# A change to a kernel

A Trainium2 kernel in Tile. Each change is traced through the code before it is run; then its result is given, and at the end why.

## The inputs

From the reference program:

~~~python
D_MODEL = 1024
BATCH = 1
SEQ = 1024
DEPTH = 1
HEAD_DIM = 64
RWKV_HEADS = 8
RWKV_WIDTH = RWKV_HEADS * HEAD_DIM
ATT_HEADS = 8
ATT_WIDTH = ATT_HEADS * HEAD_DIM
IDX_HEADS = 8
IDX_DIM = 64
DECAY_RANK = 64
AAA_RANK = 64
GATE_RANK = 128
MAX_TOPK = 256
Q_BLOCK = 128
ROPE_THETA = 10000.0
D_FF = ((8 * D_MODEL // 3 + 255) // 256) * 256
NORM_EPS = 1e-6
LNX_EPS = 64e-5
RWKV_COLS = 3 * RWKV_WIDTH + DECAY_RANK + AAA_RANK + GATE_RANK
ATT_COLS = 3 * ATT_WIDTH
IDX_COLS = IDX_HEADS * IDX_DIM + IDX_DIM + IDX_HEADS
GATE_COLS = 2 * D_MODEL
IN_COLS = RWKV_COLS + ATT_COLS + IDX_COLS + GATE_COLS
kernel_name = "hybrid_rwkv7_dsa_gated_block"
_drawn_inputs = setup_inputs
def setup_inputs(seed: int = 0) -> dict:
    key = jax.random.key(seed)
    ks = jax.random.split(key, 24)
    nrm = lambda k, shape, s: jax.random.normal(k, shape, jnp.float32) * s
    return {
        "x": jax.random.normal(ks[0], (BATCH, SEQ, D_MODEL), jnp.float32),
        "norm1_g": 1.0 + nrm(ks[1], (D_MODEL,), 0.05),
        "w_in": nrm(ks[2], (D_MODEL, IN_COLS), D_MODEL ** -0.5),
        "tshift_mu": jax.random.uniform(ks[3], (RWKV_COLS,), jnp.float32),
        "w_decay_up": nrm(ks[4], (DECAY_RANK, RWKV_WIDTH), 0.5 * DECAY_RANK ** -0.5),
        "w0": nrm(ks[5], (RWKV_WIDTH,), 0.5),
        "a_up": nrm(ks[6], (AAA_RANK, RWKV_WIDTH), 0.5 * AAA_RANK ** -0.5),
        "a0": nrm(ks[7], (RWKV_WIDTH,), 0.5),
        "g_up": nrm(ks[8], (GATE_RANK, RWKV_WIDTH), GATE_RANK ** -0.5),
        "k_k": 0.85 + nrm(ks[9], (RWKV_WIDTH,), 0.05),
        "k_a": 1.0 + nrm(ks[10], (RWKV_WIDTH,), 0.05),
        "r_k": nrm(ks[11], (RWKV_HEADS, HEAD_DIM), 0.1),
        "lnx_g": 1.0 + nrm(ks[12], (RWKV_WIDTH,), 0.05),
        "lnx_b": nrm(ks[13], (RWKV_WIDTH,), 0.01),
        "w_o_rwkv": nrm(ks[14], (RWKV_WIDTH, D_MODEL), RWKV_WIDTH ** -0.5),
        "w_o_att": nrm(ks[15], (ATT_WIDTH, D_MODEL), ATT_WIDTH ** -0.5),
        "w_out": nrm(ks[16], (D_MODEL, D_MODEL), D_MODEL ** -0.5),
        "norm2_g": 1.0 + nrm(ks[17], (D_MODEL,), 0.05),
        "w_ffn_in": nrm(ks[18], (D_MODEL, 2 * D_FF), D_MODEL ** -0.5),
        "w_ffn_out": nrm(ks[19], (D_FF, D_MODEL), D_FF ** -0.5),
        "normf_g": 1.0 + nrm(ks[20], (D_MODEL,), 0.05),
    }
def setup_inputs(seed=0):
    import zlib
    import numpy as np
    out = dict(_drawn_inputs(seed))
    spreads = {}
    factors = {'w_decay_up': 2.862, 'k_k': 50.771, 'k_a': 2.728, 'lnx_g': 3.531, 'lnx_b': 25.071}
    for name, (base, spread) in spreads.items():
        noise = np.random.default_rng([zlib.crc32(name.encode()), seed]).standard_normal(out[name].shape)
        drawn = base * np.exp(spread * noise) if base else spread * noise
        out[name] = __import__('jax').numpy.asarray(drawn.astype(out[name].dtype))
    for name, factor in factors.items():
        out[name] = (out[name] * factor).astype(out[name].dtype)
    return out
~~~

## The kernel

This version passes the check below. Parts that the changes do not touch are left out, as marked.

~~~python
import math
from collections import deque
from contextlib import ExitStack, nullcontext
import numpy as np
import concourse.bass as bass
import concourse.tile as tile
from concourse import mybir
from concourse._compat import with_exitstack
F32 = mybir.dt.float32
F32R = mybir.dt.float32r
BF16 = mybir.dt.bfloat16
I32 = mybir.dt.int32
# ... lines 13 to 20 left out
HT = 512
NFF = 22
GROUPS = [(0, 8), (8, 8), (16, 6)]
BLOCKED = range(3, 16)
HB = HT // 2
# ... lines 26 to 38 left out
def block_kernel(ctx: ExitStack, tc: tile.TileContext, ins: dict, outT: bass.AP, outR: bass.AP, stop=None, dbg=None):
    nc = tc.nc
    V, A, G, T, SY = nc.vector, nc.scalar, nc.gpsimd, nc.tensor, nc.sync
    cp = ctx.enter_context(tc.tile_pool(name="cp", bufs=1))
    wp = ctx.enter_context(tc.tile_pool(name="wp", bufs=2))
    tp = ctx.enter_context(tc.tile_pool(name="tp", bufs=4))
    dp = ctx.enter_context(tc.tile_pool(name="dp", bufs=1, space=bass.MemoryType.DRAM))
# ... lines 46 to 52 left out
    G.dma_start(kc, ins["consts"][:, 0:2, :])
# ... lines 54 to 62 left out
    widx = cp.tile([128, 8, 8], F32, name="widx")
    halo = cp.tile([128, 14], F32, name="halo")
    smp = ctx.enter_context(tc.tile_pool(name="smp", bufs=1, side="right"))
    smp.tile([128, 48], F32, name="edge")
    def scratch(name, shape):
        return [dp.tile(shape, F32, name=f"{name}{h}") for h in range(2)]
    d_rw = {ct: dp.tile([n, 128, S], F32, name=f"d_rw{ct}")
            for ct, n in ((CT_R, 4), (CT_K, 4), (CT_V, 4), (CT_WA, 1), (CT_GD, 1))}
    d_q = scratch("d_q", [2, 8, 64, HT])
    d_k = scratch("d_k", [4, 4, 64, HT])
    d_v = scratch("d_v", [4, 128, HT])
    d_iq = scratch("d_iq", [2, 8, 64, HT])
    d_ik = scratch("d_ik", [2, 64, HT])
    d_g = scratch("d_g", [16, 128, HT])
# ... lines 77 to 82 stand in the diff
    d_bs = [dp.tile([2, 4, 256], F32, name=f"d_bs{q}") for q in range(4)]
    d_n = [dp.tile([64, 32, 32], F32, name=f"d_n{q}") for q in range(4)]
    d_w = [dp.tile([64, 32, 32], F32, name=f"d_w{q}") for q in range(4)]
    def acc():
        return psA.tile([128, HT], F32, tag="acc", name="acc")
    def mix():
        return psM.tile([128, HT], F32, tag="mix", name="mix")
    def tmp():
        return tp.tile([128, HT], F32, tag="tmp", name="tmp")
    def split(hi, lo, x):
        A.activation(hi, x, AF.Copy)
        V.tensor_tensor(lo, x, hi.bitcast(F32), op=ALU.subtract)
    owed = []
    def pay():
        while owed:
            hi, lo, x = owed.pop()
            V.tensor_tensor(lo, x, hi.bitcast(F32), op=ALU.subtract)
    wq = [SY]
    def raw_weights(src, nk=8):
        st = wp.tile([128, nk, 128], F32, tag="wst", name="wst", bufs=3)
        wq[0].dma_start(st, src)
        return st
    def weights(src, nk=8, rush=True, st=None, pool=None):
        with tc.high_priority() if rush else nullcontext():
            if st is None:
                st = raw_weights(src, nk)
            hi, lo = ((pool or wp).tile([128, nk, 128], F32R, tag=tag, name=tag, bufs=8 if pool else None)
                      for tag in ("whi", "wlo"))
            split(hi, lo, st)
        return hi, lo
    def mm3(ps, w, act, nk=8, wk=0, ak=0, tok=None):
        whi, wlo = w
        ahi, alo = act
        tok = slice(0, HT) if tok is None else tok
# ... lines 117 to 125 left out
    def mm3_last(pss, ws, act, nk, tok=slice(0, HT), within=False):
# ... lines 127 to 146 left out
    def pump(n):
        credit[0] += n
        while credit[0] > 0 and fill:
            try:
                credit[0] -= abs(next(fill[0]))
            except StopIteration:
                fill.popleft()
        if not fill:
            credit[0] = 0
    beside, left = [None], [None]
    def ticks(n, m):
        for i in range(m):
            pump(n * (i + 1) // m - n * i // m)
            next(beside[0], None)
    def run(*gens):
        for g in gens:
            for _ in g:
                pass
    def run_over(gen):
        for n in gen:
            if n < 0:
                pump(-n)
    def blend(a, b, n, m):
        a, b = iter(a), iter(b)
        while a is not None or b is not None:
            for _ in range(n):
                if a is not None:
                    y = next(a, None)
# ... lines 175 to 178 left out
            for _ in range(m):
                if b is not None:
                    y = next(b, None)
# ... lines 182 to 185 left out
    def act_tiles(pool, tag, tags=None):
        hi, lo = ((tags or (f"{tag}hi", f"{tag}lo"))[i] for i in range(2))
        return (pool.tile([128, 8, HT], F32R, tag=hi, name=f"{tag}hi"),
                pool.tile([128, 8, HT], F32R, tag=lo, name=f"{tag}lo"))
    def opened(side, name, **kw):
        stack = ExitStack()
        return stack, stack.enter_context(tc.tile_pool(name=name, bufs=1, side=side, reuse_waits="tile", **kw))
    class Rms:
        def __init__(self, h, tok=slice(0, HT)):
# ... lines 195 to 204 left out
        def columns(self, rs2=None):
# ... lines 206 to 213 left out
            G.tensor_tensor(rs2[:, :n], rs[:, :n], mhalf[:, :n], op=ALU.pow)
# ... lines 215 to 226 left out
    def gsplit(hi, lo, x, gcol):
        g = par[:, gcol:gcol + 1]
        A.activation(hi, x, AF.Copy, scale=g)
        V.scalar_tensor_tensor(lo, x, g, hi.bitcast(F32), op0=ALU.mult, op1=ALU.subtract)
    def load_x(half, h, js):
        src = ins["xT"][:, half * HT:(half + 1) * HT].rearrange("(k p) t -> p k t", p=128)
        for j in js:
            SY.dma_start(h[:, j, :], src[:, j, :])
    rows = [None, None]
    def proj(ct, us, out, off=0):
        w = weights(ins["w_in"][ct])
        for half, u in enumerate(us):
            ps = acc()
            o = off if half == 0 else 0
            yield from mm3(ps[:, :HT - o], w, u, tok=slice(o, HT))
# ... lines 242 to 247 left out
        V.tensor_tensor(y, x, rows[half], op=ALU.mult)
        A.activation(s, y, AF.Copy, scale=omu[:, ct:ct + 1])
# ... lines 250 to 256 left out
    def proj_rwkv(us, pj, groups):
        for g0, n in groups:
            for j in range(n):
                st = stage(pj)
                yield from proj(g0 + j, us, lambda half, ps: shifted(st, half, g0 + j, ps))
                if g0 in (CT_R, CT_K, CT_V) and j % 2:
                    d, t = (swapped(x) for x in (d_rw[g0][j], st.rearrange("p h t -> p (h t)")))
                    for i in range(2):
                        SY.dma_start(d[:, :, i, :], t[:, :, 1 - i, :])
                else:
                    SY.dma_start(d_rw[g0][j], st.rearrange("p h t -> p (h t)"))
    def rope_a(cs, ps, half, off=0, scale=1.0):
# ... lines 269 to 273 left out
    def rope_b(cs, ps, ab, pj, dst, half, off=0, scale=1.0):
        n, t0 = HT - off, half * HT + off
        for i, op in ((1, ALU.subtract), (0, ALU.add)):
# ... lines 277 to 281 left out
            for rows_, d in dst:
                SY.dma_start(d[:, :, :, off:].rearrange("i h (p s) t -> s (h p) i t", s=2)[1 - i],
                             st[rows_, :, :n].bitcast(F32))
    def proj_rope(ct, us, pj, cs, dst, scale=1.0, off=0, acc=acc):
        wa, wb = weights(ins["w_in"][ct]), weights(ins["w_in"][ct + 1])
        for half, u in enumerate(us):
            o = off if half == 0 else 0
            ps = acc()
            yield from mm3(ps[:, :HT - o], wa, u, tok=slice(o, HT))
            ab = rope_a(cs, ps, half, o, scale)
            ps = acc()
            yield from mm3(ps[:, :HT - o], wb, u, tok=slice(o, HT))
            rope_b(cs, ps, ab, pj, dst(half), half, o, scale)
    def rope_one(cs, x, half):
        c = slice(half * HT, (half + 1) * HT)
# ... lines 297 to 303 left out
    def first(us, xp, pj, cp2, cs):
        hs = [xp[half].tile([128, 8, HT], F32, tag=f"h{half}", name="h") for half in range(2)]
        order = [(0, 0), 0, 1, (1, 0), 2, 3, (0, 1), 4, (1, 1), 5, 6, 7]
        sts = [wp.tile([128, 8, 128], F32, tag="wst", name="wst", bufs=3) for _ in range(2)]
        for x in order:
            if isinstance(x, int):
                load_x(0, hs[0], (x,))
            else:
                c = slice(4 * x[1], 4 * x[1] + 4)
                SY.dma_start(sts[x[0]][:, c], ins["w_in"][(CT_IK, CT_WA)[x[0]]][:, c])
        load_x(1, hs[1], range(8))
        SY.dma_start(cs, ins["rope"])
        ws = [tuple(wp.tile([128, 8, 128], F32R, tag=tag, name=tag) for tag in ("whi", "wlo")) for _ in range(2)]
# ... lines 317 to 319 left out
        for _ in range(9):
            T.matmul(warm[:, 0:128], zero, zero, start=True, stop=True)
        for half, h in enumerate(hs):
            for x in order:
                if isinstance(x, int):
                    gsplit(us[half][0][:, x, :], us[half][1][:, x, :], h[:, x, :], P_N1 + x)
                elif half == 0:
                    c = slice(4 * x[1], 4 * x[1] + 4)
# ... lines 328 to 332 left out
                    tc.keep_in_program_order(V.tensor_tensor(wlo[:, c], st[:, c], whi[:, c].bitcast(F32), op=ALU.subtract))
            sqs.append(Rms(h))
# ... lines 335 to 338 left out
            for i, k in ((0, 0), (0, 1), (1, 0), (1, 1), *((i, k) for k in range(2, 8) for i in range(2))):
                whi, wlo = ws[i]
                for n, (w, u) in enumerate(((whi, uhi), (wlo, uhi), (whi, ulo))):
                    T.matmul(pss[i], w[:, k, :], u[:, k, :], start=k == n == 0, stop=k == 7 and n == 2)
            raw = cp2.tile([128, HT], F32, tag=f"raw{half}", name="raw")
            A.activation(raw, pss[0], AF.Copy)
            wa = cp2.tile([128, HT], F32, tag=f"wa{half}", name="wa")
            A.activation(wa, pss[1], AF.Copy)
            raws.append((raw, wa))
# ... lines 348 to 352 left out
        def shift():
# ... lines 354 to 356 left out
            SY.dma_start(d_rw[CT_WA][0], st.rearrange("p h t -> p (h t)"))
        def rest():
            for half in range(2):
# ... lines 360 to 362 left out
                for i in range(2):
                    SY.dma_start(d_ik[half].rearrange("c (p s) t -> s p c t", s=2)[i],
                                 kst[32 * i:32 * i + 32, :, :].bitcast(F32))
        return sqs, scale, rest, shift, raws
    def proj_iq(us, pj, cs, between, sqs, scale, rest, shift, raws):
# ... lines 368 to 371 left out
        yield from mm3(psa[0][:, :HT - off], wa, us[0], tok=slice(off, HT))
# ... lines 373 to 375 left out
        for half, o in enumerate((off, 0)):
# ... lines 377 to 383 left out
        for half in range(2):
# ... lines 385 to 392 left out
    def proj_v(us, pj):
# ... lines 394 to 404 left out
        for j in range(4):
            def out(half, ps):
                if len(prev) > 1:
                    flip(*prev.pop(0))
                raw = tmp()
# ... lines 410 to 454 left out
    def rwkv(half, p, consts, ready=None, settled=None):
# ... lines 456 to 458 left out
        for q in range(2 * half, 2 * half + 2):
            c0 = q % 2 * 256
            def load(tag, ct, n):
                t = p.tile([128, n, 256], F32, tag=tag, name=tag)
                (G if q == 0 else SY).dma_start(t, d_rw[ct][:, :, q * 256:(q + 1) * 256].rearrange("c p t -> p c t"))
                return t
# ... lines 465 to 503 left out
            def sums(x):
# ... lines 505 to 662 left out
            both = [(h, pa, 64 - 64 * pa, 64 * pa) for h in range(8) for pa in range(2)]
# ... lines 664 to 714 left out
            for pr in range(2):
                yb = p.tile([128, 2, 512], F32, tag=("P", "x6")[pr], name="yb")
                yc, y2 = yb[:, 0, :], yb[:, 1, :]
                for pa in range(2):
                    c = 2 * pr + pa
                    at = [(pa ^ x, 64 - 64 * (pa ^ x), 64 * (pa ^ x)) for x in range(2)]
# ... lines 721 to 791 left out
    def masks(bp, p):
        caus = p.tile([128, 128], F32, name="caus")
        bias, kept = {}, {}
        for b in range(8):
            n = (b + 1) * 128
            if b in LATE:
                kept[b] = bp.tile([128, n], F32, name=f"kept{b}")
# ... lines 799 to 841 left out
        V.tensor_scalar(t, si, 31, 0x7fffffff, op0=ALU.arith_shift_right, op1=ALU.bitwise_and)
        V.tensor_tensor(si, si, t, op=ALU.bitwise_xor)
# ... lines 844 to 876 left out
        V.tensor_tensor(top, z, sgn, op=ALU.mult)
# ... lines 878 to 886 left out
        V.tensor_scalar(z, sgn, 32767.5, None, op0=ALU.mult)
# ... lines 888 to 890 left out
        V.tensor_tensor(low, z, sgn, op=ALU.mult)
# ... lines 892 to 906 left out
    def attend(half, p, bias):
        blocks, nk = blocks_of[half], (half + 1) * HT
        def load(hp, behind=None):
            eng = G
            k = p.tile([128, 2, 2, nk], F32R, tag="k", name="k", bufs=2)
            if behind is not None:
                for h in range(half + 1):
                    G.tensor_copy(k[:, 0, 0, h * HT:h * HT + 2], behind)
            for h in range(half + 1):
                for e in range(2):
                    eng.dma_start(k[64 * e:64 * e + 64, :, :, h * HT:(h + 1) * HT].rearrange("p i g t -> p (i g) t")
                                  .bitcast(F32), d_k[h][hp].rearrange("c p t -> p c t"))
            v = p.tile([128, nk // 128, 128], F32, tag="v", name="v", bufs=2)
            for h in range(half + 1):
                eng.dma_start(v[:, 4 * h:4 * h + 4, :],
                              d_v[h][:, :, hp * 128:(hp + 1) * 128].rearrange("t p c -> p t c"))
            return k, [], v
# ... lines 924 to 938 left out
        def load_q(hp, part):
            q = p.tile([128, 2, 256], F32R, tag="q", name="q", bufs=2 + 2 * half)
            for i in range(2):
                G.dma_start(q[64 * i:64 * i + 64, :, :].bitcast(F32),
                            d_q[half][i, 2 * hp:2 * hp + 2, :, part * 256:part * 256 + 256].rearrange("g p t -> p g t"))
            kqv[hp][1].append(q)
        def logits(hp, bi, e, kqv, sm):
# ... lines 946 to 951 left out
            for ci, (c, w) in enumerate(pieces(n)):
# ... lines 953 to 961 left out
        def logits3(bi, kqv, sm):
            k, q, v = kqv
            b = blocks[bi]
            n, toks = (b + 1) * 128, slice(bi * 128, bi * 128 + 128)
            Ls = [p.tile([128, nk], F32, tag="L", name="L", bufs=4) for _ in range(2)]
            mxs = [smp.tile([128, 2], F32, tag="mx", name="mx", bufs=4) for _ in range(2)]
            parts = [(ci, slice(c, c + w), e, mix()[:, :w]) for ci, (c, w) in enumerate(pieces(n)) for e in range(2)]
            for ci in range(0, len(parts), 2):
                for x, (i, j) in enumerate(((0, 0), (1, 0), (0, 1))):
                    for _, cols, e, ps in parts[ci:ci + 2]:
                        r = slice(64 * e, 64 * e + 64)
                        T.matmul(ps, q[r, i, toks], k[r, j, cols], start=x == 0, stop=x == 2)
            for ci, cols, e, ps in parts:
# ... lines 975 to 981 left out
        def turn(bi, L):
            b, pts = blocks[bi], []
            for c in range(0, b + 1, 4):
# ... lines 985 to 990 left out
                pts.append(pt)
# ... lines 992 to 1002 left out
        def close2(ri, py, hp):
# ... lines 1004 to 1017 left out
            SY.dma_start(d_s[hp].rearrange("e (b t) -> (e b) t", b=4), rt[0:8, 0:128])
            return None, y
        def close3(x, hp):
            rb = tmp()
            for e in range(2):
                SY.dma_start(rb[64 * e:64 * e + 64, :], d_s[hp][e].partition_broadcast(64))
            return rb, x[1]
        def close4(x, hp):
            rb, y = x
            V.tensor_tensor(rb, y, rb, op=ALU.mult)
            SY.dma_start(d_yb[half][hp], rb)
        def close(closing):
            step, hp, x = closing.pop()
            if step == 2:
                closing.append((3 if half else 4, hp, close2(x, pys[hp], hp)))
            elif step == 3:
                closing.append((4, hp, close3(x, hp)))
            else:
                close4(x, hp)
# ... lines 1037 to 1039 left out
        for i in range(len(units) + 2 if half else 0):
# ... lines 1041 to 1049 left out
            if i >= 2:
# ... lines 1051 to 1053 left out
                values(bi2, ptss.pop(i - 2), kqv[hp2], pys[hp2])
# ... lines 1055 to 1057 left out
            if i >= 2:
                if bi2 == 3:
                    closing.append((2, hp2, ri))
                elif closing:
                    close(closing)
            if 0 <= i - 1 < len(units):
                ptss[i - 1] = []
                for e in range(2):
                    ptss[i - 1].append(turn(units[i - 1][1], Ls[i - 1][e]))
                    yield (5, 6)[e]
                    if e == 0 and i >= 2 and bi2 == 3:
                        close(closing)
        for i in range(0 if half else len(units) + 2):
            if i < len(units):
                hp, bi = units[i]
                if i == 0:
                    kqv[hp] = load(hp)
                    load_q(hp, 0)
                    load_q(hp, 1)
                if bi == 2 and hp < 3:
                    kqv[hp + 1] = load(hp + 1, sms[hp][:, 0, :] if half else None)
# ... lines 1079 to 1083 left out
            for e in range(2):
                if i < len(units):
                    Ls[i].append(logits(hp, bi, e, kqv[hp], sms[hp]))
                    yield 5 if half else (bi + 3) // 2
                if 0 <= i - 1 < len(units):
                    ptss.setdefault(i - 1, []).append(turn(units[i - 1][1], Ls[i - 1][e]))
                    yield 4 if half else (units[i - 1][1] + 3) // 2
            if i >= 2:
# ... lines 1092 to 1094 left out
                values(bi2, ptss.pop(i - 2), kqv[hp2], pys[hp2])
# ... lines 1096 to 1098 left out
                if bi2 == 3:
                    closing.append((2, hp2, ri))
                elif closing:
                    close(closing)
        while closing:
            yield -6
            close(closing)
    def merge(half, zp, zs):
        yt = yhi, ylo = act_tiles(zp, "y", ("s0", "s1"))
        mt = act_tiles(zp, "m", ("s2", "s3"))
        for j in range(8):
            SY.dma_start(ylo[:, j, :].bitcast(F32), (d_ya if j < 4 else d_yb)[half][j % 4])
        def gates(d):
            ga, gb = tmp(), tmp()
            SY.dma_start(ga, d_g[half][d])
            SY.dma_start(gb, d_g[half][8 + d])
# ... lines 1115 to 1120 left out
        ahead = [weights(ins["w_o"][d]) for d in range(2)] if half == 0 else []
        for d in range(8):
            w = ahead[d] if d < len(ahead) else weights(ins["w_o"][d])
# ... lines 1124 to 1131 left out
            with tc.high_priority() if pb else nullcontext():
# ... lines 1133 to 1141 left out
            V.scalar_tensor_tensor(mt[1][:, d, :], ga, 0.5, mt[0][:, d, :].bitcast(F32), op0=ALU.mult,
                                   op1=ALU.subtract)
        yield -10
        h = zp.tile([128, 8, HT], F32, tag="s0", name="h")
        load_x(half, h, range(8))
        sq = Rms(h)
        zt = zhi, zlo = act_tiles(zp, "z", ("s1", "s3")) if half == 0 else (None, None)
# ... lines 1149 to 1152 left out
        for d in range(8):
# ... lines 1154 to 1159 left out
            if half == 0:
                A.activation(zhi[:, d, :], h[:, d, :], AF.Copy, scale=par[:, P_N2 + d:P_N2 + d + 1])
            SY.dma_start(d_h[half][d], h[:, d, :])
            sq.add(d)
        if half == 1:
            zs.append(sq)
            return
        for d in range(8):
            V.scalar_tensor_tensor(zlo[:, d, :], h[:, d, :], par[:, P_N2 + d:P_N2 + d + 1],
                                   zhi[:, d, :].bitcast(F32), op0=ALU.mult, op1=ALU.subtract)
        zs.extend((zt, sq))
    def mm3_two(pss, w, act):
        (whi, wlo), (ahi, alo) = w, act
        for terms in (((whi, ahi), (wlo, ahi)), ((whi, alo),)):
            for j, ps in enumerate(pss):
# ... lines 1175 to 1179 left out
    def mm3_late(pss, ws, act):
        ahi, alo = act
        for ks in (range(7), range(7, 8)):
            for ps, (whi, wlo) in zip(pss, ws):
# ... lines 1184 to 1187 left out
        for ps, (whi, _) in zip(pss, ws):
# ... lines 1189 to 1191 left out
    def ffn_in(f, zs, gi):
        z, sq = zs[:2]
        g0, gn = GROUPS[gi]
        for j in range(gn):
            pg, pu = acc(), acc()
            src = [ins["w_ffn_in"][2 * (g0 + j) + i] for i in range(2)]
            if gi == j == 0:
                ws = [weights(x) for x in src]
                first_ = mm3_late([pg, pu], ws, z)
                for i, n in enumerate(first_):
# ... lines 1202 to 1204 left out
                zs.append(sq.row())
                yield 4
            else:
                yield from mm3(pg, weights(src[0]), z)
                yield from mm3(pu, weights(src[1]), z)
# ... lines 1210 to 1215 left out
            left[0] = V.tensor_tensor(t, t, x, op=ALU.mult)
            pay()
            if gi == 0 and j == 2:
                A.activation(f[0][:, j, :], t, AF.Copy)
                owed.append((f[0][:, j, :], f[1][:, j, :], t))
            else:
                split(f[0][:, j, :], f[1][:, j, :], t)
    def ffn_out(half, f, gi):
        gn = GROUPS[gi][1]
        pay()
        src, dst = d_h[half], d_h[half]
        if half == 0:
            src, dst = (d_r if gi else d_h[0]), d_r
        def w(d):
            return weights(ins["w_fo0"][gi, d], gn)
        pss = [acc() for _ in range(2)]
# ... lines 1232 to 1244 stand in the diff
            self.xs = xs
        def __getitem__(self, at):
            return self.xs[at[1]][:, at[2]]
    def out_first(h, f, sqs):
        gn = GROUPS[-1][1]
        sqs.append(Rms(h))
        for d in range(8):
            G.dma_start(h[:, d, :], d_r[d])
        def w(d):
            return weights(ins["w_fo1"][d], gn)
        pss = [acc()]
        yield from mm3_last(pss, [w(0)], f, gn)
        for d in range(8):
            if d < len(pss):
                ps = pss[d]
            else:
                ps = acc()
                yield from mm3(ps, w(d), f, nk=gn)
            V.tensor_tensor(h[:, d, :], h[:, d, :], ps, op=ALU.add)
            sqs[0].add(d)
    def norm_out(half, sq, shared=(), stores=None, held=()):
# ... lines 1266 to 1275 left out
        for k in [*shared, *(k for k in range(8) if k not in (*shared, *held)), *held]:
# ... lines 1277 to 1279 left out
            if k in shared:
                G.tensor_tensor(u, u, row, op=ALU.mult)
# ... lines 1282 to 1284 left out
            if k in shared:
                stores.append((dst, u))
            else:
                SY.dma_start(dst, u)
    def finish_out(half, zp, f, beside):
        gn, n = GROUPS[-1][1], HT - 128
        tok, last = slice(0, n), slice(n, HT)
        h = zp.tile([128, 8, HT], F32, tag="s1", name="h")
        for d in range(8):
            G.dma_start(h[:, d, :], d_h[half][d])
        with tc.tile_pool(name="wf", bufs=1, side="left", reuse_waits="tile") as wf:
            whi, wlo = (wf.tile([128, 8, gn, 128], F32R, name=f"wf{i}") for i in range(2))
# ... lines 1297 to 1299 left out
            G.dma_start(grow, ins["normf"].partition_broadcast(128))
            def w(d):
                with tc.high_priority():
                    split(whi[:, d], wlo[:, d], raw_weights(ins["w_fo1"][d], gn))
                return whi[:, d], wlo[:, d]
            sq = Rms(h, tok)
            pss = [acc()[:, :n] for _ in range(3)]
            run(mm3_last(pss, [w(d) for d in range(3)], f, gn, tok))
            for d in range(8):
                if d < 3:
                    ps = pss[d]
                else:
                    ps = acc()[:, :n]
                    run(mm3(ps, w(d), f, nk=gn, tok=tok))
                V.tensor_tensor(h[:, d, tok], h[:, d, tok], ps, op=ALU.add)
                sq.add(d)
                if d in (2, 3, 4):
                    next(beside, None)
# ... lines 1318 to 1325 left out
            next(before)
            for g, (c, m) in enumerate(((0, 4), (4, 2), (6, 2))):
                cols = slice(c * 128, (c + m) * 128)
                ps = acc()[:, :m * 128]
                for k in range(gn):
                    for a, b in ((f[0], whi), (f[1], whi), (f[0], wlo)):
                        T.matmul(ps, a[:, k, last], b[:, c:c + m, k, :], start=k == 0 and a is f[0] and b is whi,
                                 stop=k == gn - 1 and b is wlo)
# ... lines 1334 to 1336 left out
                    if (g, k) in ((0, 2), (1, 3)):
                        next(before, None)
                x, sum_ = tmp()[:, :m * 128], ss[:, g:g + 1]
                if g < 2:
                    with tc.high_priority():
                        V.tensor_tensor(hT[:, cols], hT[:, cols], ps, op=ALU.add)
                    A.activation(x, hT[:, cols], AF.Square, accum_out=sum_)
                    with tc.high_priority():
# ... lines 1345 to 1350 left out
            total = V.tensor_scalar(sum_, sum_, 1.0 / D, ss[:, 1:2], op0=ALU.mult, op1=ALU.add)
            with tc.issue_after(total.ins):
                next(before, None)
            rs = ss[:, 3:4]
            G.tensor_tensor(rs, sum_, mhalf[:, 0:1], op=ALU.pow)
            A.activation(out[:, 0:512], hT[:, 0:512], AF.Copy, scale=rs)
            A.dma_start(outR[:, 0:512], out[:, 0:512])
            V.scalar_tensor_tensor(out[:, cols], ps, rs, grow[:, cols], op0=ALU.mult, op1=ALU.mult)
            V.tensor_scalar(out[:, 512:768], hT[:, 512:768], rs, None, op0=ALU.mult)
            SY.dma_start(outR[:, 512:1024], out[:, 512:1024])
    def ffn(zp, zs):
        for gi in range(len(GROUPS) - 1):
            f = act_tiles(zp, "f", ("s2", "s0"))
# ... lines 1364 to 1374 stand in the diff
        b = {(r, c): h[:, 4 * r:4 * r + 4, HB * c:HB * c + HB] for r in range(2) for c in range(2)}
        ts = {i: tuple(op.tile([128, 4, HB], F32R, name=f"t{i}{n}") for n in ("hi", "lo")) for i in range(1, 5)}
        def steps():
            for k in range(8):
                V.scalar_tensor_tensor(h[:, k, :], h[:, k, :], par[:, P_N2 + k:P_N2 + k + 1], row,
                                       op0=ALU.mult, op1=ALU.mult)
                G.dma_start(d_z[1][k], h[:, k, :])
                split(zhi[:, k, :], zlo[:, k, :], h[:, k, :])
                yield
            x, y = b[0, 0], b[0, 1]
            V.tensor_tensor(x, x, y, op=ALU.subtract)
            split(*ts[1], x)
            yield
            V.tensor_tensor(y, b[1, 1], y, op=ALU.subtract)
            for i, o in ((2, b[1, 1]), (4, b[1, 0])):
                V.scalar_tensor_tensor(x, x, -1.0, o, op0=ALU.mult, op1=ALU.subtract)
                split(*ts[i], x)
                yield
            split(*ts[3], y)
            yield
        return z, ts, steps()
    def product(ps, w, a, opens=False):
        (whi, wlo), (ahi, alo) = w, a
        for k in range(4):
            T.matmul(ps, whi[:, k, :], ahi[:, k, :], start=opens and k == 0, stop=False, skip_group_check=True)
# ... lines 1400 to 1406 stand in the diff
            raw = wr[0].tile([128, 4, 4, 128], F32, tag="raw", name="raw", bufs=2)
            def steps():
                g, u = (raw_weights(ins["w_ffn_in"][2 * J + i]) for i in range(2))
                for i, a, b in ((0, u[:, 0:4], u[:, 4:8]), (3, g[:, 0:4], u[:, 0:4])):
                    V.tensor_tensor(raw[:, i], a, b, op=ALU.add)
                    yield
                V.tensor_tensor(raw[:, 1], raw[:, 0], g[:, 0:4], op=ALU.add)
                V.tensor_tensor(raw[:, 2], raw[:, 1], g[:, 4:8], op=ALU.add)
                yield
                for i in (0, 2):
                    split(hi[:, i:i + 2], lo[:, i:i + 2], raw[:, i:i + 2])
                    yield
                gs = weights(None, st=g, rush=False)
                yield
                split(hi[:, 4], lo[:, 4], u[:, 4:8])
                w = [tuple(x[:, 4 * i:4 * i + 4] for x in gs) for i in range(2)]
                out.extend(w + [(hi[:, i], lo[:, i]) for i in range(5)])
                while True:
                    yield
            return steps()
        ready, nxt, prev = {}, [iter(())], []
        def other(J):
            if J in BLOCKED:
                ready[J] = []
                nxt[0] = prepare(J, ready[J])
            else:
                nxt[0] = iter(())
        def last_block():
            x, w, m5, t, j, f = prev.pop()
            product(x, w, ts[4])
# ... lines 1437 to 1439 left out
        def pair(J, j, f, ends):
            a11, a12, s1, s2, s4, s3, a22 = ready.pop(J)
            x, y, p = mix()[:, :HB], acc()[:, :HB], mix()[:, :HB]
            c, m5 = tmp(), wr[1].tile([128, HB], F32, tag="m5", name="m5", bufs=2)
            product(x, a11, zb[0, 0], True)
            A.activation(c[:, :HB], x, AF.Copy)
            next(nxt[0], None)
            yield 6
            product(y, s1, ts[1], True)
            A.activation(m5, y, AF.Copy)
            next(nxt[0], None)
            yield 6
            product(p, a12, zb[1, 0], True)
            V.tensor_tensor(c[:, :HB], c[:, :HB], p, op=ALU.add)
            next(nxt[0], None)
            yield 6
            product(x, s2, ts[2])
            A.activation(c[:, HB:], x, AF.Copy)
            next(nxt[0], None)
            yield 6
            if prev:
                last_block()
                yield 6
            t = tmp()
            def low():
                product(y, s4, zb[1, 1])
                V.tensor_tensor(c[:, HB:], c[:, HB:], y, op=ALU.add)
                A.activation(t, c, AF.Silu)
                next(nxt[0], None)
            def high():
                product(x, s3, ts[3])
                V.tensor_tensor(m5, x, m5, op=ALU.add)
                next(nxt[0], None)
            for step in ((high, low) if ends else (low, high)):
                step()
                yield 6
            for _ in range(2):
                next(nxt[0], None)
            prev.append((x, a22, m5, t, j, f))
            if ends:
                last_block()
                yield 6
        for gi, (g0, gn) in enumerate(GROUPS[:-1]):
            f = act_tiles(zp, "f", ("s2", "s0"))
            for j in range(gn):
# ... lines 1485 to 1491 stand in the diff
                pss = [acc(), acc()]
                for i, ps in enumerate(pss):
                    for n in mm3(ps, weights(ins["w_ffn_in"][2 * J + i]), z):
                        yield n
                    for _ in range(4):
                        next(nxt[0], None)
                    next(steps, None)
                t = tmp()
                A.activation(t, pss[0], AF.Silu)
                V.tensor_tensor(t, pss[1], t, op=ALU.mult)
                split(f[0][:, j, :], f[1][:, j, :], t)
            if gi == 0:
                done, left = 0, 24 * gn
                for n in ffn_out(1, f, gi):
                    yield n
                    if done < left - 48 <= done + n:
                        other(g0 + gn)
                    elif done >= left - 48:
                        next(nxt[0], None)
                    done += n
                for _ in range(8):
                    next(nxt[0], None)
        kept.append(f)
# ... lines 1515 to 1521 stand in the diff
            self.p, self.b22 = p, (z1hi[:, 4:8], z1lo[:, 4:8])
# ... lines 1523 to 1558 stand in the diff
            out = self.ready[J] = {}
            p = self.p
            def steps():
                g, u = (raw_weights(ins["w_ffn_in"][2 * J + i]) for i in range(2))
                a, b = slice(0, 4), slice(4, 8)
                hi, lo = weights(None, st=g, rush=False)
                out["a11"], out["a12"] = ((hi[:, c], lo[:, c]) for c in (a, b))
                yield
                s = p.tile([128, 4, 128], F32, tag="s", name="s")
                V.tensor_tensor(s, u[:, a], u[:, b], op=ALU.add)
                V.tensor_tensor(g[:, a], g[:, a], u[:, a], op=ALU.subtract)
                V.tensor_tensor(u[:, a], u[:, b], g[:, a], op=ALU.subtract)
                yield
                hi, lo = (wp.tile([128, 8, 128], F32R, tag=tag, name=tag) for tag in ("whi", "wlo"))
                split(hi[:, a], lo[:, a], s)
                split(hi[:, b], lo[:, b], u[:, a])
                out["s1"], out["s2"] = ((hi[:, c], lo[:, c]) for c in (a, b))
                yield
                V.tensor_tensor(g[:, b], g[:, b], u[:, a], op=ALU.subtract)
                hi, lo = (p.tile([128, 8, 128], F32R, tag=f"c{n}", name=f"c{n}") for n in ("hi", "lo"))
                split(hi, lo, g)
                out["s3"], out["s4"] = ((hi[:, c], lo[:, c]) for c in (a, b))
                yield
                hi, lo = (p.tile([128, 4, 128], F32R, tag=f"a{n}", name=f"a{n}") for n in ("hi", "lo"))
                split(hi, lo, u[:, b])
                out["a22"] = hi, lo
                while True:
                    yield
            return steps()
        def step(self):
            next(self.nxt, None)
        def last(self):
            x, w, m5, c1, c2, d0, d1 = self.prev.pop()
# ... lines 1592 to 1596 left out
        def pair(self, J, d0, d1, ends):
            w, t = self.ready.pop(J), self.t
            x, y, p = mix(), acc(), mix()
            c1, m5 = tmp(), tp.tile([128, HT], F32, tag="sacc", name="m5", bufs=2)
            product(x, w["a11"], self.b11, True)
            A.activation(c1, x, AF.Copy)
            yield
            product(y, w["s1"], t[1], True)
            A.activation(m5, y, AF.Copy)
            yield
            product(p, w["a12"], self.b21, True)
            V.tensor_tensor(c1, c1, p, op=ALU.add)
            self.step()
            yield
            c2 = tmp()
            product(x, w["s2"], t[2])
            A.activation(c2, x, AF.Copy)
            self.step()
            yield
            if self.prev:
                self.last()
                yield
            next(self.now)
            A.activation(c1, c1, AF.Silu)
            product(y, w["s4"], self.b22)
            V.tensor_tensor(c2, c2, y, op=ALU.add)
            self.step()
            yield
            product(x, w["s3"], t[3])
            V.tensor_tensor(m5, x, m5, op=ALU.add)
            A.activation(c2, c2, AF.Silu)
            self.step()
            yield
            self.prev.append((x, w["a22"], m5, c1, c2, d0, d1))
            if ends:
                self.last()
                yield
        def begin(self, J):
            self.now, self.nxt = self.nxt, self.prepare(J) if J < NFF else iter(())
        def pairs(self, f):
            g0, gn = GROUPS[-1]
            self.outputs()
            his, los = ([x[:, 6 + j, :] for j in range(2)] + [y[:, j, :] for j in range(4)] for x, y in zip(f, self.f0))
            for j in range(gn):
                self.begin(g0 + j + 1)
                yield from self.pair(g0 + j, (his[j], los[j]), tuple(x[:, j, :] for x in f), j == gn - 1)
            self.first = Tiles(his), Tiles(los)
# ... lines 1644 to 1648 left out
    for half in (1, 0):
        st, up = opened("left", f"up{half}")
        su.append(st)
        us.insert(0, act_tiles(up, f"u{half}"))
    sb, bp = opened("right", "bp")
    sc_, cp2 = opened("right", "cs")
    caus, bias, kept = masks(bp, cp2)
    cs = cp2.tile([128, 2, S], F32, name="cs")
    sx = [opened("right", f"xp{half}") for half in range(2)]
    spj, pj = opened("left", "pj")
    run(proj_iq(us, pj, cs, proj_rwkv(us, pj, [(CT_GD, 1)]), *first(us, [p for _, p in sx], pj, cp2, cs)))
    for st, _ in reversed(sx):
        st.close()
    ss, sp = opened("right", "se")
    ss1, sp1 = opened("right", "se1")
    fill.append(chain(proj_rwkv(us, pj, [(CT_K, 4), (CT_R, 4), (CT_V, 4)]), proj_qk(us, pj, cs)))
    pump(64)
    scs = scores(sp, sp1, caus, kept)
    ss1.close()
    junkl = bp.tile([128, S], I8, name="junkl")
    with tc.tile_pool(name="se2", bufs=1, side="right", reuse_waits="tile") as sp2:
        order = [5, 2, 4, 3]
        for b in order + LATE:
            image(scs[b], sp2.tile([128, (b + 1) * 128], I32, tag="im", name="im", bufs=2))
            pump(10)
        junk = [sp2.tile([128, S], BF16, tag=f"junk{i}", name="junk") for i in range(2)]
        for y in select(sp2, [scs[b] for b in order], order, 2, bias, *junk,
                        lambda n: sp2.tile([128, S], BF16, tag="mk", name="mk", bufs=4)[:, :n]):
            pump((17, 18, 22)[y])
    run(*fill)
    fill.clear()
    fill.append(proj_v(us, pj))
    beside[0] = select(bp, [kept[b] for b in LATE], LATE, 0, bias, None, junkl,
                  lambda n: tmp().bitcast(BF16)[:, :n])
    fill.append(proj_gates(0, us[0], range(16)))
    ss.close()
    sc_.close()
    wq[0] = A
    sr, rp = opened("right", "rw")
    consts = rwkv_consts(rp)
    at0 = []
    def att0():
        spj.close()
        su.pop().close()
        at0.append(opened("right", "at0"))
        gates = proj_gates(1, us[1], range(16))
        for _ in range(16):
            yield next(gates)
        yield from blend(attend(0, at0[0][1], bias), gates, 2, 2)
    fill.append(att0())
    rwkv(0, rp, consts)
    zps, z0, merging = [], [], []
    def ready():
        run(*fill)
        fill.clear()
        at0[0][0].close()
        su.pop().close()
        zps.append(opened("left", "zp0"))
        merging.append(merge(0, zps[0][1], z0))
        next(merging[0])
    def settled():
        next(merging[0])
        fill.append(chain(merging[0], ffn(zps[0][1], z0)))
    rwkv(1, rp, consts, ready, settled)
    wq[0] = SY
    sz0, zp0 = zps[0]
    sr.close()
    with tc.tile_pool(name="at1", bufs=1, side="right", reuse_waits="tile") as ap:
# ... lines 1717 to 1729 stand in the diff
    row = z1[0].row()
    pump(4)
    z, ts, steps = operands(zp1, op, z1[0], row)
    for _ in range(8):
        next(steps)
        pump(9)
    run(*fill)
# ... lines 1737 to 1758 stand in the diff
    run(out_first(h, both.first, sq0))
    sj.close()
    finish_out(1, zp1, f, norm_out(0, sq0[0]))
    sz1.close()
def _consts():
    i = np.arange(128)
    p, f = i[:, None], i[None, :]
    k = np.zeros((128, 3, 128), np.float32)
    k[:, K_ID] = p == f
    k[:, K_ONE] = 1.0
    k[:, K_CAUS] = np.where(f <= p, 0.0, NEG)
    return k
def _rope():
    inv = (np.float32(1.0) / np.power(np.float32(10000.0), np.arange(32, dtype=np.float32) * np.float32(2.0)
# ... lines 1773 to 1816 left out
def kernel(**inputs):
# ... lines 1818 to 1821 left out
    ins = {k: nc.dram_tensor(f"in_{k}", v.shape, mybir.dt.from_np(v.dtype), kind="ExternalInput").ap()
# ... lines 1823 to 1830 left out
~~~

## The check

Each version is built for the chip and then run in the instruction-level simulator with its race detector on. The run must end, and the outputs must be finite and agree with the reference within bounds. A version can fail by a data race, a semaphore race, a deadlock, NaN or inf, wrong values, a read of memory that it has not written, or a refusal by the build. The simulator fills memory that was never written with NaN and refuses most reads of bytes that still belong to an earlier tile. Tile gives a tile its slot at its first write; tiles of one tag take their slots in the order in which the code first writes them, while other ready work may be reordered; a deadlock over slots is found when the kernel is built.

## Change 1, to the kernel above

~~~diff
--- before.py
+++ after.py
@@ -77,6 +77,7 @@
     d_h = scratch("d_h", [8, 128, HT])
     d_r = dp.tile([8, 128, HT], F32, name="d_r")
     d_z = scratch("d_z", [8, 128, HT])
+    d_t = {i: dp.tile([4, 128, HT], F32, name=f"d_t{i}") for i in range(1, 5)}
     d_ya = scratch("d_ya", [4, 128, HT])
     d_yb = scratch("d_yb", [4, 128, HT])
     d_s = dp.tile([4, 2, HT], F32, name="d_s")
@@ -1232,13 +1233,15 @@
         yield from mm3_last(pss, [w(d) for d in range(len(pss))], f, gn, within=half == 1)
         for d in range(8):
             t = tmp()
-            SY.dma_start(t, src[d])
+            early = half == 0 and gi
+            (G if early else SY).dma_start(t, src[d])
             if d < len(pss):
                 ps = pss[d]
             else:
                 ps = acc()
                 yield from mm3(ps, w(d), f, nk=gn)
-            V.tensor_tensor(t, t, ps, op=ALU.add)
+            with tc.high_priority() if early else nullcontext():
+                V.tensor_tensor(t, t, ps, op=ALU.add)
             SY.dma_start(dst[d], t)
     class Tiles:
         def __init__(self, xs):
@@ -1364,11 +1367,34 @@
             yield from ffn_in(f, zs, gi)
             yield from ffn_out(0, f, gi)
     def park(p, row):
+        def load(k):
+            t = p.tile([128, HT], F32, tag="n", name="n", bufs=4)
+            G.dma_start(t, d_h[0][k])
+            return t
+        ts = [load(k) for k in range(4)]
         for k in range(8):
-            t = p.tile([128, HT], F32, name=f"n{k}")
-            G.dma_start(t, d_h[0][k])
+            t = ts.pop(0)
             V.scalar_tensor_tensor(t, t, par[:, P_N2 + k:P_N2 + k + 1], row, op0=ALU.mult, op1=ALU.mult)
             G.dma_start(d_z[0][k], t)
+            if k < 4:
+                ts.append(load(4 + k))
+            yield
+    def joint_sums(p):
+        def load(k):
+            ts = []
+            for half in range(2):
+                for r in range(2):
+                    t = p.tile([128, HT], F32, tag="n", name="n", bufs=4)
+                    G.dma_start(t, d_z[half][4 * r + k])
+                    ts.append(t)
+            return ts
+        for k in range(4):
+            z11, z21, z12, z22 = load(k)
+            yield
+            for i, out, x, y in ((1, z11, z12, z11), (3, z12, z22, z12), (2, z22, z22, z11), (4, z21, z21, z22)):
+                V.tensor_tensor(out, x, y, op=ALU.subtract)
+                G.dma_start(d_t[i][k], out)
+                yield
     def operands(zp, op, sq, row):
         h = sq.h
         z = zhi, zlo = act_tiles(zp, "z", ("s1", "s3"))
@@ -1400,7 +1426,7 @@
             T.matmul(ps, whi[:, k, :], alo[:, k, :], start=False, stop=False, skip_group_check=True)
         for k in range(4):
             T.matmul(ps, wlo[:, k, :], ahi[:, k, :], start=False, stop=k == 3, skip_group_check=True)
-    def ffn_blocked(zp, z, ts, steps, wr, kept):
+    def ffn_blocked(zp, z, ts, steps, wr, kept, sums):
         zb = {(r, c): tuple(x[:, 4 * r:4 * r + 4, HB * c:HB * c + HB] for x in z) for r in range(2) for c in range(2)}
         def prepare(J, out):
             hi, lo = (wr[0].tile([128, 5, 4, 128], F32R, tag=f"b{n}", name=f"b{n}", bufs=2) for n in ("hi", "lo"))
@@ -1485,7 +1511,10 @@
                 J = g0 + j
                 if J in BLOCKED:
                     other(J + 1 if j < gn - 1 else -1)
-                    yield from pair(J, j, f, j == gn - 1 or J + 1 not in BLOCKED)
+                    for i, n in enumerate(pair(J, j, f, j == gn - 1 or J + 1 not in BLOCKED)):
+                        yield n
+                        if i < 5 and J > BLOCKED[0]:
+                            next(sums, None)
                     continue
                 if J + 1 in BLOCKED:
                     other(J + 1)
@@ -1515,7 +1544,6 @@
     class Joint:
         def __init__(self, p, z1):
             z1hi, z1lo = z1
-            self.raw = [p.tile([128, 4, HT], F32, tag=f"f0{n}", name="raw") for n in ("hi", "lo")]
             self.t = {1: (z1hi[:, 0:4], z1lo[:, 0:4])}
             for i in (2, 4, 3):
                 self.t[i] = tuple(p.tile([128, 4, HT], F32R, name=f"j{i}{n}") for n in ("hi", "lo"))
@@ -1523,36 +1551,30 @@
             self.z0 = tuple(p.tile([128, 8, HT], F32R, name=f"z0{n}") for n in ("lo", "hi"))[::-1]
             self.b11, self.b21 = (tuple(x[:, 4 * r:4 * r + 4] for x in self.z0) for r in range(2))
             self.ready, self.nxt, self.now, self.prev = {}, iter(()), iter(()), []
+        def operand(self, parts, src, q):
+            hi, lo = parts
+            two = [slice(2 * i, 2 * i + 2) for i in range(2)]
+            for c in two:
+                q.dma_start(lo[:, c].bitcast(F32), src[c].rearrange("k p t -> p k t"))
+            yield
+            for c in two:
+                for k in range(c.start, c.stop):
+                    A.activation(hi[:, k], lo[:, k].bitcast(F32), AF.Copy)
+                V.tensor_tensor(lo[:, c], lo[:, c].bitcast(F32), hi[:, c].bitcast(F32), op=ALU.subtract)
+                yield
         def mixed(self):
-            t, (zhi, zlo) = self.t, self.z0
-            r1, r2 = self.raw
-            for j in range(4):
-                for r in range(2):
-                    G.dma_start(zlo[:, 4 * r + j, :].bitcast(F32), d_z[0][4 * r + j])
-                    G.dma_start(t[3][1 - r][:, j, :].bitcast(F32), d_z[1][4 * r + j])
-            z11, z21 = (zlo[:, 4 * r:4 * r + 4, :].bitcast(F32) for r in range(2))
-            z12, z22 = t[3][1].bitcast(F32), t[3][0].bitcast(F32)
-            two = [slice(2 * i, 2 * i + 2) for i in range(2)]
-            def less(out, x, y):
-                for c in two:
-                    V.tensor_tensor(out[:, c], x[:, c], y[:, c], op=ALU.subtract)
+            t = self.t
+            first = [self.operand(self.b11, d_z[0][0:4], G), self.operand(t[1], d_t[1], G),
+                     self.operand(self.b21, d_z[0][4:8], G)]
+            rest = [self.operand(t[i], d_t[i], SY) for i in (2, 3, 4)]
+            for x in first:
+                next(x)
+            yield
+            for x, ahead in zip(first + rest, rest + [iter(())] * 3):
+                next(ahead, None)
+                for _ in range(2):
+                    next(x)
                     yield
-            def parts(hi, lo, x):
-                for c in two:
-                    for k in range(c.start, c.stop):
-                        A.activation(hi[:, k], x[:, k], AF.Copy)
-                    V.tensor_tensor(lo[:, c], x[:, c], hi[:, c].bitcast(F32), op=ALU.subtract)
-                    yield
-            yield from less(r1, z12, z11)
-            yield from parts(*self.b11, z11)
-            yield from less(r2, z22, r1)
-            yield from parts(*t[1], r1)
-            yield from less(r1, z21, r2)
-            yield from parts(*self.b21, z21)
-            yield from parts(*t[2], r2)
-            yield from less(r2, z22, z12)
-            yield from parts(*t[3], r2)
-            yield from parts(*t[4], r1)
         def outputs(self):
             self.f0 = [self.p.tile([128, 4, HT], F32R, tag=f"f0{n}", name=f"f0{n}") for n in ("hi", "lo")]
         def prepare(self, J):
@@ -1717,13 +1739,15 @@
         pump(130)
         for n in attend(1, ap, bias):
             pump(abs(n))
-    szn, zn = opened("left", "zn")
-    park(zn, z0[2])
-    szn.close()
     sb.close()
     (sz1, zp1), z1, f1, sq0 = opened("right", "zp1"), [], [], []
     sop, op = opened("right", "op")
-    run_over(merge(1, zp1, z1))
+    parking = park(op, z0[2])
+    for i, n in enumerate(merge(1, zp1, z1)):
+        if n < 0:
+            pump(-n)
+        elif i > 8 and i % 4 == 0:
+            next(parking, None)
     pump(14)
     z1[0].columns()
     pump(14)
@@ -1737,22 +1761,23 @@
     fill.clear()
     sz0.close()
     sw, wr0 = opened("left", "wr")
-    run(ffn_blocked(zp1, z, ts, steps, [wr0, op], f1))
+    run(ffn_blocked(zp1, z, ts, steps, [wr0, op], f1, joint_sums(op)))
     sop.close()
     sw.close()
     sj, jp = opened("left", "jp")
     both = Joint(jp, z)
     mixing = both.mixed()
     both.begin(GROUPS[-1][0])
-    done = 0
+    next(mixing)
+    done = at = 0
     for n in ffn_out(1, f1[0], 1):
-        next(mixing, None)
         done += n
+        while done >= 16 + 12 * at:
+            next(mixing, None)
+            at += 1
         if done > 172:
             with tc.high_priority():
                 both.step()
-    for _ in mixing:
-        pass
     f = act_tiles(zp1, "f", ("s2", "s0"))
     run(both.pairs(f))
     h = zp1.tile([128, 8, HT], F32, tag="s3", name="h")
~~~

### Trace

1. Hunks in order.
- `d_t`: four DRAM tiles `[4, 128, HT]` in `dp`.
- `ffn_out`: for half 0 with `gi` = 1, the load of `t` moves to the G queue and the add gets high priority.
- `park`: becomes a generator with tag `n`, bufs 4, and is moved from pool `zn` to `op`.
- `joint_sums`: new. It reads `d_z` and writes `d_t`, with the same tag `n` in `op`.
- `ffn_blocked`: takes `sums` and advances it inside the pairs.
- `Joint`: loses `raw` and gains `operand`. `mixed` is rewritten to load `d_z[0]` and `d_t`.
- Main: `zn` is gone, `parking` is stepped over `merge(1)`, `mixing` is paced by `done`, and the final drain loop is gone.

2. `d_t` has keys 1..4 with four rows each. `joint_sums` stores `d_t[i][k]` for i in (1,3,2,4), k in 0..3. Those are all 16 rows, provided the generator is fully driven (step 7).

3. `early = half == 0 and gi`: for half 0 and `gi` = 1, `src` is `d_r` and `dst` is `d_r`. `G.dma_start(t, d_r[d])` reads what the `gi` = 0 pass stored from SY. The two are on different queues, so only a semaphore orders them; `d_r` is a tile of `dp`, tracked by Tile, and the wait follows from that. The later `SY.dma_start(dst[d], t)` reads `t`, which depends on the add, which depends on the load. The write after read on `d_r[d]` is therefore ordered by data. Can the priority invert the slots of `tmp`? The first write of `t` is the DMA, which is outside the priority block. The add allocates nothing, so the tag order stands.

4. `park` slots: the first `next` emits loads 0..3 into four slots, then the multiply of tile 0, its store, and `load(4)`. That load needs the slot of tile 0, whose accessors (V, G store) precede it in the code. At k = 3, `load(7)` reuses tile 3's slot after its store. From k = 4 there is no load, and four tiles remain to pop. At k = 7 the list holds one and ends empty. There is no slot cycle.
- Sources: `d_h[0]` is written by `merge(0)`. `ffn_out(0, ...)` writes only `d_r`, so the delay loses nothing.
- Row: `z0[2]` is evaluated at the call, in the same place as before. Does the row tile live long enough? Its consumers in `ffn_in` may still be in `fill`, which is drained by `run(*fill)` after `z1[0].row()`. The parking uses all precede `z1[0].row()`. The allocation lines of `Rms` are left out.

5. Is `parking` driven 8 times? Nothing drains it after the loop, so fewer than eight calls leaves rows of `d_z[0]` unwritten, which would be NaN. It is called at non-negative yields with i = 12, 16, ..., so the eighth call falls at i = 40 if no negative yield lands on a multiple of 4. `merge(1)` holds sixteen three-term products with nk = 4, as many matmuls as eight with nk = 8, and then eight with nk = 8. By the passing count `24 * gn` for eight products, that is 2 x 8 x 24 = 384 units. Reaching index 40 needs 41 yields, so an average of at most about 9 units per yield is enough. One yield per eight matmuls gives 48 yields, and i = 12..44 makes nine calls. The yield lines of `mm3` and `mm3_two` are left out, so this stays the open risk, though moderate granularity satisfies it.

6. Space. `op` grows by 4 x 2 KiB. While `zp0` is open: zp0 64, zp1 64, `op` 32 + 2 + 8 = 42, `wp` 12 + 16 = 28, `tp` 8 + 4 = 12, so 210 KiB plus the constants. Does that exceed the room? The passing Joint phase holds `jp`: j tiles 48, z0 32, f0 16, s 2, c 8, a 4 = 110. With zp1 64, wp 28 and tp 12 it makes 214 KiB plus the same constants. The passing version already fits a larger sum than the new peak, 215040 bytes against 219136. The `wr` phase is 56 + 64 + 42 + 28 + 12 = 202. Removing `raw` does not shrink `jp`, because `outputs` takes the same tag sizes.

7. `joint_sums` calls: each k yields 1 + 4, twenty in all, and the last store is emitted in call 20. Pairs with `J > BLOCKED[0]` = 3 are J = 4..15. Each has at least six yields, so i = 0..4 gives five calls, 60 in total. The generator ends at J = 8, before `sop.close()`.
- Source readiness: `d_z[1][k]` is stored in all eight `next(steps)` calls, before `ffn_blocked`. `d_z[0]` comes from step 5.
- Slots: load k = 1 needs four slots whose V and G users were emitted for k = 0. On G the stores precede the loads, so nothing waits on a later instruction.

8. Values. `ts` is filled half outer, r inner: z11 = (0, r0), z21 = (0, r1), z12 = (1, r0), z22 = (1, r1), matching the unpack. Then:
- i = 1: z11 := z12 - z11, the old first `r1`.
- i = 3: z12 := z22 - z12. The old t3 was z22 - z12.
- i = 2: z22 := z22 - z11, where z11 is now t1. The old one was z22 - r1.
- i = 4: z21 := z21 - z22, where z22 is now t2. The old one was z21 - r2.

Each overwritten tile is read later only in its new meaning. The d_t[1] store reads z11, which is not rewritten. d_t[2]'s store reads z22, also final. The in-place full-width subtractions have identical input and output patterns.

9. `operand`: `lo[:, c]` is `[128, 2, 512]` and `src[c]` rearranged is `[128, 2, 512]`. The SBUF partition is dim 0, as the Trainium skill's SBUF page requires. The DMA bitcasts to F32 on both sides, so no cast is asked of SY. For k in c the activation writes `hi[:, k]`, and V then writes the F32R `lo` in place.
- `t[1]` overwrites the z1 halves 0:4. `b22` keeps 4:8, and d_z[1] had been saved. The reads of `z` by `ffn_blocked` are earlier, and Tile orders the DMA after them.

10. `mixed` count: the first `next` loads b11, t1, b21 and yields. In the zip, x = 0, 1, 2 start loads of t2, t3, t4. By x = 3 each of `rest` has passed its load yield, so two `next(x)` do both halves and never hit StopIteration (three yields each). That is 12 more yields. Driving: the total of `done` is 24 x 8 = 192. Thresholds are 16 + 12·at: at = 0 gives 16, at = 6 gives 88, and the twelfth call (at = 11) comes at 148. At least twelve calls happen, with 15 possible, and all operands are emitted before `done > 172` starts `both.step()`. Dropping the drain loop loses nothing.

11. Queue order in Joint: G issues loads of `d_t[1]` and SY those of `d_t[2..4]`, while the stores were on G. The DMA page says that neither queue nor engine orders a read after a write. The completion wait comes from Tile's tracking of the DRAM tile `d_t`. All the stores precede in the code, so no cycle forms.

12. Weighing. The counts, algebra, slots and space that could be checked close. The riskiest new access is the read of `d_z[0][4:8]`, whose last rows rest on eight calls of `next(parking, None)` under `elif i > 8 and i % 4 == 0`. The deciding yields are unseen, but the work of `merge(1)` makes eight likely. If it failed, NaN or an unwritten read would come first. The forecast is a pass.

Verdict before the run: it passes the check (chance of passing: 84 in 100).

### Result

The version passed the check. It also gave the right result on a Trainium2 chip.

## Why change 1 passed

A near version deadlocked:

~~~text
DeadlockException: Deadlock detected!
Tile h_15786 (needed by I-15788, InstDMACopy from kernel.py::1255) is waiting for a slot of tag 's3' of pool 'zp1' (bufs=1); all of that tag's slots are held by zlo_12352.
Tile h_16027 (needed by I-16028, InstDMACopy from kernel.py::1297) is waiting for a slot of tag 's1' of pool 'zp1' (bufs=1); all of that tag's slots are held by zhi_12351.
Tile whi_14946 (needed by I-14948, InstActivation from kernel.py::94) is waiting for a slot of tag 'whi' (without tag= or offset=, a tile's tag is its name) of pool 'wp' (bufs=2); all of that tag's slots are held by whi_14834, whi_14914.
[cut]
~~~

From that version to this one:

~~~diff
--- before.py
+++ after.py
@@ -1770,10 +1770,13 @@
     both.begin(GROUPS[-1][0])
     next(mixing)
-    order = [mixing] * 8 + [both.nxt] + [mixing] * 2 + [both.nxt] * 2 + [mixing] * 2 + [both.nxt] * 2
-    done = 0
+    done = at = 0
     for n in ffn_out(1, f1[0], 1):
         done += n
-        while order and done >= 16 + 11 * (15 - len(order)):
-            next(order.pop(0), None)
+        while done >= 16 + 12 * at:
+            next(mixing, None)
+            at += 1
+        if done > 172:
+            with tc.high_priority():
+                both.step()
     f = act_tiles(zp1, "f", ("s2", "s0"))
     run(both.pairs(f))
~~~

The loop over `ffn_out(1, f1[0], 1)` is the place most easily broken. Tag `whi` of `wp` has two slots. `prepare` takes one in its first step (`weights(None, st=g, rush=False)`) and the other in its third. Beyond the subtractions that split them, those tiles are read only by the products in `both.pairs(f)`, so both slots stay held until then.

The near version put `both.nxt` among the entries of `order`. By its formula the first such step falls at `done` 82 and the third at 126. `ffn_out` runs to 192, 24 per output tile, so later `w(d)` calls still need `whi`. The message fits: `whi_14946` waits while `whi_14834` and `whi_14914` hold both slots. The holders' readers include `product(y, w["s1"], t[1], True)`, whose `acc` tile is first written after those of `ffn_out`. The waits of `h_15786` and `h_16027` on `s3` and `s1` are likely consequences, since Joint still reads `z`.

Here `if done > 172:` holds the steps back. The last tile starts at 168 and its `w(d)` is evaluated before `mm3` yields, so every `whi` of `ffn_out` comes first. The slot order is a rule of Tile given with the check. `mixed` takes no `wp` tile.

The trace in hindsight. The forecast was right, but the nearest danger was only brushed. Step 10 decided the data side: twelve further calls, the last at 148, all before 172. It used `done > 172` only as a time mark and did not ask who holds `whi`.

Recounted: a statement is false, without effect on the forecast. Step 9 says that the DMA bitcasts on both sides; the code bitcasts only `lo[:, c]`, and the sources `d_z` and `d_t` are F32 tiles already, so there is still no cast.

Step 5 rested on the left-out yields of `mm3` and `mm3_two`, plus a guess of 48 yields. The pass settles that all of `d_z[0]` is written before it is read. Step 4 left open the life of the `Rms` row, and step 6 lacked the size of the constants; the pass settles both. The chip result also supports the DMA ordering of steps 3 and 11, which step 11 rightly took from completion waits.

To carry over. When operand preparation is interleaved with another generator that draws on the same tag, count the slots that tiles with later readers already hold, and check that the other generator's last tile of that tag is requested before they fill the tag.
